# Stage hand-over in `Kit.credit` and `Kit.begin`: the all-engine barrier kept for the first stage only

A Trainium2 kernel in raw Bass, reviewed for correctness before it was run.

## The reference

~~~python
import math
import jax, jax.numpy as jnp
from jax import lax
import numpy as np
D_MODEL = 1024
BATCH = 1
SEQ = 512
DEPTH = 1
MIX_WIDTH = D_MODEL
MOBA_WIDTH = MIX_WIDTH // 2
MOBA_HEAD_DIM = 64
MOBA_HEADS = MOBA_WIDTH // MOBA_HEAD_DIM
MOBA_BLOCK = 256
MOBA_TOPK = 3
QUERY_CHUNK = 128
GDN_WIDTH = MIX_WIDTH - MOBA_WIDTH
GDN_HEAD_DIM = 128
GDN_HEADS = GDN_WIDTH // GDN_HEAD_DIM
GDN_CONV = 4
GDN_CHUNK = 64
IN_SPLITS = (MOBA_WIDTH,) * 4 + (GDN_WIDTH,) * 4 + (GDN_HEADS, GDN_HEADS)
IN_WIDTH = sum(IN_SPLITS)
RMS_EPS = 1e-6
NEG_INF = -1e30
def rms_norm(x, w):
    xf = x.astype(jnp.float32)
    y = xf * lax.rsqrt(jnp.mean(xf * xf, axis=-1, keepdims=True) + RMS_EPS)
    return (y * w.astype(jnp.float32)).astype(x.dtype)
def alibi_slopes(n_heads):
    start = 2.0 ** (-8.0 / n_heads)
    return jnp.asarray(start ** np.arange(1, n_heads + 1), dtype=jnp.float32)
def moba_attention(q, k, v):
    B, T, H, dh = q.shape
    nb = -(-T // MOBA_BLOCK)
    pad = nb * MOBA_BLOCK - T
    n_qc = T // QUERY_CHUNK
    k_sel = min(MOBA_TOPK, nb - 1)
    scale = dh ** -0.5
    slopes = alibi_slopes(H)
    qh = q.transpose(0, 2, 1, 3)
    pad_cfg = ((0, 0), (0, pad), (0, 0), (0, 0))
    kb = jnp.pad(k, pad_cfg).reshape(B, nb, MOBA_BLOCK, H, dh).transpose(0, 3, 1, 2, 4)
    vb = jnp.pad(v, pad_cfg).reshape(B, nb, MOBA_BLOCK, H, dh).transpose(0, 3, 1, 2, 4)
    kbar = jnp.mean(kb.astype(jnp.float32), axis=3)
    blk_off = jnp.arange(MOBA_BLOCK)
    head_idx = jnp.arange(H)[:, None, None]
    def chunk_attend(step):
        bi = step // n_qc
        q0 = (step % n_qc) * QUERY_CHUNK
        own = q0 // MOBA_BLOCK
        qc = lax.dynamic_slice_in_dim(qh[bi], q0, QUERY_CHUNK, axis=1)
        kb_b, vb_b = kb[bi], vb[bi]
        t_pos = q0 + jnp.arange(QUERY_CHUNK)
        k_own = lax.dynamic_index_in_dim(kb_b, own, axis=1, keepdims=False)
        v_own = lax.dynamic_index_in_dim(vb_b, own, axis=1, keepdims=False)
        dist_own = (t_pos[:, None] - (own * MOBA_BLOCK + blk_off)[None, :]).astype(jnp.float32)
        logit_own = (jnp.einsum('hqd,hkd->hqk', qc, k_own).astype(jnp.float32) * scale
                     - slopes[:, None, None] * dist_own)
        logit_own = jnp.where(dist_own >= 0, logit_own, NEG_INF)
        if k_sel == 0:
            p = jax.nn.softmax(logit_own, axis=-1).astype(v.dtype)
            return jnp.einsum('hqk,hkd->hqd', p, v_own)
        gate = jnp.einsum('hqd,hnd->hqn', qc.astype(jnp.float32), kbar[bi])
        gate = jnp.where(jnp.arange(nb) < own, gate, NEG_INF)
        _, sel = lax.top_k(gate, k_sel)
        k_g = kb_b[head_idx, sel]
        v_g = vb_b[head_idx, sel]
        s_sel = sel[..., None] * MOBA_BLOCK + blk_off
        dist_sel = (t_pos[None, :, None, None] - s_sel).astype(jnp.float32)
        logit_sel = (jnp.einsum('hqd,hqnkd->hqnk', qc, k_g).astype(jnp.float32) * scale
                     - slopes[:, None, None, None] * dist_sel)
        valid = (jnp.arange(k_sel) < own)[None, None, :, None]
        logit_sel = jnp.where(valid, logit_sel, NEG_INF).reshape(H, QUERY_CHUNK, k_sel * MOBA_BLOCK)
        p = jax.nn.softmax(jnp.concatenate([logit_sel, logit_own], axis=-1), axis=-1).astype(v.dtype)
        p_sel = p[..., :k_sel * MOBA_BLOCK].reshape(H, QUERY_CHUNK, k_sel, MOBA_BLOCK)
        p_own = p[..., k_sel * MOBA_BLOCK:]
        return (jnp.einsum('hqnk,hqnkd->hqd', p_sel, v_g)
                + jnp.einsum('hqk,hkd->hqd', p_own, v_own))
    out = lax.map(chunk_attend, jnp.arange(B * n_qc))
    out = out.reshape(B, n_qc, H, QUERY_CHUNK, dh).transpose(0, 1, 3, 2, 4)
    return out.reshape(B, T, H * dh)
def causal_depthwise_conv(x, w):
    K, C = w.shape
    return lax.conv_general_dilated(
        x, w[:, None, :].astype(x.dtype), window_strides=(1,), padding=((K - 1, 0),),
        dimension_numbers=('NWC', 'WIO', 'NWC'), feature_group_count=C)
def l2_normalize(x):
    return x * lax.rsqrt(jnp.sum(x * x, axis=-1, keepdims=True) + RMS_EPS)
def gated_delta_rule(q, k, v, g, beta):
    B, T, H, dk = q.shape
    dv = v.shape[-1]
    C = GDN_CHUNK
    nc = T // C
    q = l2_normalize(q) * (dk ** -0.5)
    k = l2_normalize(k)
    def chunks(t):
        return t.reshape(B, nc, C, H, -1).transpose(1, 0, 3, 2, 4)
    q, k, v = chunks(q), chunks(k), chunks(v)
    beta = beta.reshape(B, nc, C, H).transpose(1, 0, 3, 2)
    gc = jnp.cumsum(g.reshape(B, nc, C, H).transpose(1, 0, 3, 2), axis=-1)
    causal = jnp.tril(jnp.ones((C, C), dtype=bool))
    strict = jnp.tril(jnp.ones((C, C), dtype=bool), -1)
    decay = jnp.exp(jnp.where(causal, gc[..., :, None] - gc[..., None, :], -jnp.inf))
    k_beta = k * beta[..., None]
    a = jnp.where(strict, jnp.einsum('nbhid,nbhjd->nbhij', k_beta, k) * decay, 0.0)
    eye = jnp.eye(C, dtype=jnp.float32)
    t_inv = lax.linalg.triangular_solve(a + eye, jnp.broadcast_to(eye, a.shape),
                                        left_side=True, lower=True, unit_diagonal=True)
    u = t_inv @ (v * beta[..., None])
    w = t_inv @ (k_beta * jnp.exp(gc)[..., None])
    intra = jnp.where(causal, jnp.einsum('nbhid,nbhjd->nbhij', q, k) * decay, 0.0)
    q_dec = q * jnp.exp(gc)[..., None]
    k_dec = k * jnp.exp(gc[..., -1:] - gc)[..., None]
    g_last = jnp.exp(gc[..., -1])
    def step(S, xs):
        q_i, k_i, u_i, w_i, intra_i, gl = xs
        v_new = u_i - w_i @ S
        o = q_i @ S + intra_i @ v_new
        S = S * gl[..., None, None] + jnp.einsum('bhcd,bhce->bhde', k_i, v_new)
        return S, o
    S0 = jnp.zeros((B, H, dk, dv), dtype=jnp.float32)
    _, o = lax.scan(step, S0, (q_dec, k_dec, u, w, intra, g_last))
    return o.transpose(1, 0, 3, 2, 4).reshape(B, T, H, dv)
def hybrid_layer(x, norm_pre_w, w_in, conv_w, a_log, dt_bias, gdn_norm_w, w_out, norm_post_w):
    B, T, _ = x.shape
    h = rms_norm(x, norm_pre_w)
    proj = h @ w_in.astype(x.dtype)
    split_at = list(np.cumsum(IN_SPLITS)[:-1])
    a_q, a_k, a_v, a_z, d_q, d_k, d_v, d_z, d_b, d_a = jnp.split(proj, split_at, axis=-1)
    heads_a = lambda t: t.reshape(B, T, MOBA_HEADS, MOBA_HEAD_DIM)
    moba_out = moba_attention(heads_a(a_q), heads_a(a_k), heads_a(a_v)) * jax.nn.silu(a_z)
    qkv = jax.nn.silu(causal_depthwise_conv(jnp.concatenate([d_q, d_k, d_v], axis=-1), conv_w))
    g_q, g_k, g_v = jnp.split(qkv, 3, axis=-1)
    heads_b = lambda t: t.reshape(B, T, GDN_HEADS, GDN_HEAD_DIM).astype(jnp.float32)
    beta = jax.nn.sigmoid(d_b.astype(jnp.float32))
    g = -jnp.exp(a_log.astype(jnp.float32)) * jax.nn.softplus(
        d_a.astype(jnp.float32) + dt_bias.astype(jnp.float32))
    o = gated_delta_rule(heads_b(g_q), heads_b(g_k), heads_b(g_v), g, beta)
    gdn_out = rms_norm(o, gdn_norm_w).reshape(B, T, GDN_WIDTH).astype(x.dtype) * jax.nn.silu(d_z)
    mixed = jnp.concatenate([moba_out, gdn_out], axis=-1) @ w_out.astype(x.dtype)
    return x + rms_norm(mixed, norm_post_w)
def first_inputs(seed: int = 0) -> dict:
    key = jax.random.key(seed)
    ks = jax.random.split(key, 9)
    f32 = jnp.float32
    x = jax.random.normal(ks[0], (BATCH, SEQ, D_MODEL), f32)
    norm_pre_w = 1.0 + 0.05 * jax.random.normal(ks[1], (DEPTH, D_MODEL), f32)
    w_in = jax.random.normal(ks[2], (DEPTH, D_MODEL, IN_WIDTH), f32) * D_MODEL ** -0.5
    conv_w = jax.random.normal(ks[3], (DEPTH, GDN_CONV, 3 * GDN_WIDTH), f32) * GDN_CONV ** -0.5
    a_log = jnp.log(jax.random.uniform(ks[4], (DEPTH, GDN_HEADS), f32, minval=1.0, maxval=16.0))
    dt = jnp.exp(jax.random.uniform(ks[5], (DEPTH, GDN_HEADS), f32,
                                    minval=math.log(1e-3), maxval=math.log(1e-1)))
    dt_bias = dt + jnp.log(-jnp.expm1(-dt))
    gdn_norm_w = 1.0 + 0.05 * jax.random.normal(ks[6], (DEPTH, GDN_HEAD_DIM), f32)
    w_out = jax.random.normal(ks[7], (DEPTH, MIX_WIDTH, D_MODEL), f32) * MIX_WIDTH ** -0.5
    norm_post_w = 1.0 + 0.05 * jax.random.normal(ks[8], (DEPTH, D_MODEL), f32)
    return {"x": x, "norm_pre_w": norm_pre_w, "w_in": w_in, "conv_w": conv_w,
            "a_log": a_log, "dt_bias": dt_bias, "gdn_norm_w": gdn_norm_w,
            "w_out": w_out, "norm_post_w": norm_post_w}
def first_block(x, norm_pre_w, w_in, conv_w, a_log, dt_bias, gdn_norm_w, w_out, norm_post_w):
    for layer in range(DEPTH):
        x = hybrid_layer(x, norm_pre_w[layer], w_in[layer], conv_w[layer], a_log[layer],
                         dt_bias[layer], gdn_norm_w[layer], w_out[layer], norm_post_w[layer])
    return x
CHUNK = 64
EPS = 1e-6
LRU_WIDTH = D_MODEL
LRU_HEADS = 8
LRU_HEAD_DIM = LRU_WIDTH // LRU_HEADS
LRU_CONV = 4
LRU_C = 8.0
CONV_WIDTH = D_MODEL
CONV_GROUPS = 8
CONV_K = 3
N_BRANCHES = 2
IN_COLS = 2 * LRU_WIDTH + 3 * CONV_WIDTH + N_BRANCHES * D_MODEL
PEER_HEADS = 8
PEER_NKEYS = 128
PEER_N = PEER_NKEYS * PEER_NKEYS
PEER_DKEY = 256
PEER_HALF = PEER_DKEY // 2
PEER_TOPK = 16
PEER_BLOCK = 128
def rmsnorm(x, g):
    xf = x.astype(jnp.float32)
    y = xf * lax.rsqrt(jnp.mean(xf * xf, axis=-1, keepdims=True) + EPS)
    return (y * g.astype(jnp.float32)).astype(x.dtype)
def causal_dwconv(x, w):
    k, c = w.shape
    return lax.conv_general_dilated(
        x, w[:, None, :].astype(x.dtype), window_strides=(1,), padding=[(k - 1, 0)],
        dimension_numbers=("NWC", "WIO", "NWC"), feature_group_count=c)
def rg_lru(x, w_a, b_a, w_x, b_x, lam):
    b, s, _ = x.shape
    xh = x.reshape(b, s, LRU_HEADS, LRU_HEAD_DIM)
    r = jax.nn.sigmoid(jnp.einsum("bshi,hij->bshj", xh, w_a).reshape(b, s, LRU_WIDTH) + b_a)
    i = jax.nn.sigmoid(jnp.einsum("bshi,hij->bshj", xh, w_x).reshape(b, s, LRU_WIDTH) + b_x)
    log_a = (-LRU_C * r.astype(jnp.float32)) * jax.nn.softplus(-lam.astype(jnp.float32))
    a = jnp.exp(log_a)
    mult = jnp.sqrt(-jnp.expm1(2.0 * log_a))
    u = mult * (i * x).astype(jnp.float32)
    def combine(left, right):
        a1, b1 = left
        a2, b2 = right
        return a1 * a2, a2 * b1 + b2
    _, h = lax.associative_scan(combine, (a, u), axis=1)
    return h.astype(x.dtype)
def token_mixers(xn, w_in, conv_a_w, conv_a_b, w_a, b_a, w_x, b_x, lam, conv_b_w, w_out):
    p = xn @ w_in
    splits = [LRU_WIDTH, 2 * LRU_WIDTH, 2 * LRU_WIDTH + CONV_WIDTH,
              2 * LRU_WIDTH + 2 * CONV_WIDTH, 2 * LRU_WIDTH + 3 * CONV_WIDTH,
              2 * LRU_WIDTH + 3 * CONV_WIDTH + D_MODEL]
    xa, ga, vb, bb, cb, ma, mb = jnp.split(p, splits, axis=-1)
    ya = rg_lru(causal_dwconv(xa, conv_a_w) + conv_a_b, w_a, b_a, w_x, b_x, lam) * jax.nn.gelu(ga)
    yb = bb * causal_dwconv(cb * vb, conv_b_w)
    merged = jax.nn.sigmoid(ma) * ya + jax.nn.sigmoid(mb) * yb
    return merged @ w_out
def peer(xn, w_q, sub_keys, u_tab, v_tab):
    b, s, d = xn.shape
    t = xn.reshape(-1, d)
    n_tok = t.shape[0]
    q = (t @ w_q).reshape(n_tok, PEER_HEADS, 2, PEER_HALF)
    sc = jnp.einsum("thpk,hpnk->thpn", q, sub_keys).astype(jnp.float32)
    s_top, i_top = lax.top_k(sc, PEER_TOPK)
    cand = s_top[:, :, 0, :, None] + s_top[:, :, 1, None, :]
    cand_idx = i_top[:, :, 0, :, None] * PEER_NKEYS + i_top[:, :, 1, None, :]
    kk = PEER_TOPK * PEER_TOPK
    best, pos = lax.top_k(cand.reshape(n_tok, PEER_HEADS, kk), PEER_TOPK)
    idx = jnp.take_along_axis(cand_idx.reshape(n_tok, PEER_HEADS, kk), pos, axis=-1)
    g = jax.nn.softmax(best, axis=-1).astype(xn.dtype)
    nb = n_tok // PEER_BLOCK
    def block(args):
        tb, ib, gb = args
        ue = u_tab[ib]
        act = jax.nn.gelu(jnp.einsum("phkd,pd->phk", ue, tb))
        ve = v_tab[ib]
        return jnp.einsum("phk,phkd->pd", gb * act, ve)
    out = lax.map(block, (t.reshape(nb, PEER_BLOCK, d),
                          idx.reshape(nb, PEER_BLOCK, PEER_HEADS, PEER_TOPK),
                          g.reshape(nb, PEER_BLOCK, PEER_HEADS, PEER_TOPK)))
    return out.reshape(b, s, d)
def second_inputs(seed: int = 0) -> dict:
    key = jax.random.key(seed)
    ks = jax.random.split(key, 20)
    f = jnp.float32
    L = DEPTH
    def nrm(k, shape, scale):
        return jax.random.normal(k, shape, f) * scale
    x = nrm(ks[0], (BATCH, SEQ, D_MODEL), 1.0)
    norm1_g = 1.0 + nrm(ks[1], (L, D_MODEL), 0.02)
    w_in = nrm(ks[2], (L, D_MODEL, IN_COLS), D_MODEL ** -0.5)
    conv_a_w = nrm(ks[3], (L, LRU_CONV, LRU_WIDTH), LRU_CONV ** -0.5)
    conv_a_b = nrm(ks[4], (L, LRU_WIDTH), 0.01)
    w_a = nrm(ks[5], (L, LRU_HEADS, LRU_HEAD_DIM, LRU_HEAD_DIM), LRU_HEAD_DIM ** -0.5)
    b_a = nrm(ks[6], (L, LRU_WIDTH), 0.01)
    w_x = nrm(ks[7], (L, LRU_HEADS, LRU_HEAD_DIM, LRU_HEAD_DIM), LRU_HEAD_DIM ** -0.5)
    b_x = nrm(ks[8], (L, LRU_WIDTH), 0.01)
    a_init = jax.random.uniform(ks[9], (L, LRU_WIDTH), f, 0.9, 0.999)
    sig = a_init ** (1.0 / LRU_C)
    lru_lambda = jnp.log(sig) - jnp.log1p(-sig)
    conv_b_w = nrm(ks[10], (L, CONV_K, CONV_WIDTH), CONV_K ** -0.5)
    w_out = nrm(ks[11], (L, D_MODEL, D_MODEL), D_MODEL ** -0.5)
    norm2_g = 1.0 + nrm(ks[12], (L, D_MODEL), 0.02)
    peer_wq = nrm(ks[13], (L, D_MODEL, PEER_HEADS * PEER_DKEY), D_MODEL ** -0.5)
    peer_subkeys = nrm(ks[14], (L, PEER_HEADS, 2, PEER_NKEYS, PEER_HALF), PEER_HALF ** -0.5)
    peer_u = nrm(ks[15], (L, PEER_N, D_MODEL), D_MODEL ** -0.5)
    peer_v = nrm(ks[16], (L, PEER_N, D_MODEL), PEER_HEADS ** -0.5)
    final_g = 1.0 + nrm(ks[17], (D_MODEL,), 0.02)
    return {"x": x, "norm1_g": norm1_g, "w_in": w_in, "conv_a_w": conv_a_w, "conv_a_b": conv_a_b,
            "w_a": w_a, "b_a": b_a, "w_x": w_x, "b_x": b_x, "lru_lambda": lru_lambda,
            "conv_b_w": conv_b_w, "w_out": w_out, "norm2_g": norm2_g, "peer_wq": peer_wq,
            "peer_subkeys": peer_subkeys, "peer_u": peer_u, "peer_v": peer_v, "final_g": final_g}
def second_block(x, norm1_g, w_in, conv_a_w, conv_a_b, w_a, b_a, w_x, b_x, lru_lambda,
              conv_b_w, w_out, norm2_g, peer_wq, peer_subkeys, peer_u, peer_v, final_g):
    h = x
    for l in range(DEPTH):
        xn = rmsnorm(h, norm1_g[l])
        h = h + token_mixers(xn, w_in[l], conv_a_w[l], conv_a_b[l], w_a[l], b_a[l], w_x[l], b_x[l],
                             lru_lambda[l], conv_b_w[l], w_out[l])
        h = h + peer(rmsnorm(h, norm2_g[l]), peer_wq[l], peer_subkeys[l], peer_u[l], peer_v[l])
    return rmsnorm(h, final_g)
def setup_inputs(seed=0):
    out = dict(first_inputs(seed))
    for name, value in second_inputs(seed + 1).items():
        if name != "x":
            out[name + "_2"] = value
    return out
def reference(
    x, norm_pre_w, w_in, conv_w, a_log, dt_bias, gdn_norm_w, w_out, norm_post_w, norm1_g_2,
    w_in_2, conv_a_w_2, conv_a_b_2, w_a_2, b_a_2, w_x_2, b_x_2, lru_lambda_2, conv_b_w_2,
    w_out_2, norm2_g_2, peer_wq_2, peer_subkeys_2, peer_u_2, peer_v_2, final_g_2,
):
    x = first_block(
        x, norm_pre_w, w_in, conv_w, a_log, dt_bias, gdn_norm_w, w_out, norm_post_w,
    )
    return second_block(
        x, norm1_g_2, w_in_2, conv_a_w_2, conv_a_b_2, w_a_2, b_a_2, w_x_2, b_x_2, lru_lambda_2,
        conv_b_w_2, w_out_2, norm2_g_2, peer_wq_2, peer_subkeys_2, peer_u_2, peer_v_2,
        final_g_2,
    )
_drawn_inputs = setup_inputs
def setup_inputs(seed=0):
    import zlib
    import numpy as np
    out = dict(_drawn_inputs(seed))
    spreads = {}
    factors = {'norm1_g_2': 2.831,
     'conv_a_b_2': 15.427,
     'b_a_2': 64.0,
     'b_x_2': 64.0,
     'norm2_g_2': 26.392,
     'final_g_2': 8.077}
    for name, (base, spread) in spreads.items():
        noise = np.random.default_rng([zlib.crc32(name.encode()), seed]).standard_normal(out[name].shape)
        drawn = base * np.exp(spread * noise) if base else spread * noise
        out[name] = __import__('jax').numpy.asarray(drawn.astype(out[name].dtype))
    for name, factor in factors.items():
        out[name] = (out[name] * factor).astype(out[name].dtype)
    return out
~~~

## The kernel before

This version passed the check below.

Parts that the change does not touch are left out, as marked.

~~~python
from contextlib import ExitStack
from itertools import groupby
import concourse.bass as bass
from concourse import mybir
F32 = mybir.dt.float32
F32R = mybir.dt.float32r
BF16 = mybir.dt.bfloat16
U32 = mybir.dt.uint32
ALU = mybir.AluOpType
ACT = mybir.ActivationFunctionType
AX_X = mybir.AxisListType.X
P = 128
T = 512
TT = T // P
D = 1024
DC = D // P
EPS = 1e-6
NEG = -1e30
A_HEADS, A_DH = 8, 64
Q0, K0, V0, Z0 = 0, 4, 8, 12
DQ0, DK0, DV0, DZ0 = 16, 20, 24, 28
PROJ = 32
Z_FROM = 24
DP0 = 12
G_HEADS = 4
G_CONV = 4
BA = 2 * G_HEADS
LEVELS = 7
SEC = 256
L_HEADS = 8
PEER_HEADS, NKEYS, TOPK = 8, 128, 16
EXPERT_TILES = NKEYS
EARLY = 24
DENSE = T - P
LAST = TT - 1
SLOTS = 5
GROUPS = 2 * PEER_HEADS
COLS, _at = {}, 0
for _name, _n in (("norm_pre", 8), ("norm1", 8), ("norm2", 8), ("conv", 48), ("conv_a", 32),
                  ("conv_a_b", 8), ("b_a", 8), ("b_x", 8), ("conv_b", 24), ("lam", 8)):
    COLS[_name] = (_at, _n)
    _at += _n
NCOLS = _at
COLS_A = COLS["conv_a"][0]
class Chain:
    def __init__(self, eng, sem, i=None, per=0, done=0):
        self.eng, self.sem, self.i, self.per, self.n, self.done = eng, sem, i, per, 0, done
    def value(self):
        return self.done + self.n if self.i is None else self.i * self.per + (self.done + self.n)
    def add(self, ins):
        self.n += 1
        ins.then_inc(self.sem, 1)
    def wait(self):
        self.eng.wait_ge(self.sem, self.value())
    def __call__(self, ins):
        self.add(ins)
        self.wait()
    def end(self):
        assert self.i is None or self.n == self.per, (self.n, self.per)
def after(count):
    return count + 1
class Kit:
    def __init__(self, nc, ctx):
        self.nc, self.ctx, self.used, self.over = nc, ctx, [], []
    def sb(self, name, shape, dt=F32, ctx=None, side=None):
        return (ctx or self.ctx).enter_context(self.nc.sbuf_tensor(name, shape, dt, side=side))
    def sem(self, name):
        self.used.append(self.nc.alloc_semaphore(name=name))
        return self.used[-1]
    def credit(self):
        engines = (self.nc.sync, self.nc.scalar, self.nc.vector, self.nc.tensor)
        for n, sem in enumerate(self.used):
            engines[n % len(engines)].sem_inc(sem, 1)
        self.begin()
    def begin(self):
        self.nc.all_engine_barrier()
        for _, group in groupby(enumerate(self.over), lambda at: at[1].num - at[0]):
            nums = [sem.num for _, sem in group]
            self.nc.gpsimd.sem_clear(range(nums[0], nums[-1] + 1))
        for sem in self.over:
            self.nc.release_semaphore(sem)
        self.over = []
    def end_stage(self):
        self.over, self.used = self.over + self.used, []
    def sems(self, name, n):
        return [self.sem(f"{name}{i}") for i in range(n)]
def refined_rsqrt(chain, dve, out, root, square_sum, tmp, scale):
    chain(dve.tensor_scalar(square_sum, square_sum, scale, EPS, ALU.mult, ALU.add))
    chain(dve.reciprocal(out, root))
    chain(dve.tensor_tensor(tmp, out, out, ALU.mult))
    chain(dve.tensor_tensor(tmp, tmp, square_sum, ALU.mult))
    chain(dve.tensor_scalar(tmp, tmp, -0.5, 1.5, ALU.mult, ALU.add))
    chain(dve.tensor_tensor(out, out, tmp, ALU.mult))
class NormAndTurn:
    def __init__(self, nc, k, tag, out, weight, xs, stat, rooted=False):
        self.k, self.out, self.w0, self.xs, self.stat, self.rooted = k, out, COLS[weight][0], xs, stat, rooted
        self.vec, self.sq, self.root, self.scaled, self.turned, self.his, self.los = (
            k.sem(f"{tag}_{n}") for n in ("vec", "sq", "root", "scaled", "turned", "hi", "lo"))
    def squares(self, act, x_in=None):
        k, stat = self.k, self.stat
        for t in range(TT):
            if x_in is not None:
                act.wait_ge(x_in[t], 16)
            act.activation(self.xs[t], k.xh[:, t, :], ACT.Square, accum_out=stat[:, t:t + 1]).then_inc(self.sq, 1)
        act.wait_ge(self.sq, TT)
        act.activation(stat[:, TT:2 * TT], stat[:, 0:TT], ACT.Sqrt, scale=1.0 / D, bias=k.eps[:, 0:1]).then_inc(self.root, 1)
    def highs(self, act):
        k = self.k
        for c in range(DC):
            act.wait_ge(self.turned, c + 1)
            act.activation(self.out[0][:, c, :], k.ps[c][:, :], ACT.Copy, scale=k.cols[:, self.w0 + c:self.w0 + c + 1]
                           ).then_inc(self.his, 1)
    def scale(self, dve):
        k, stat = self.k, self.stat
        if not self.rooted:
            dve.wait_ge(self.root, 1)
        refined_rsqrt(Chain(dve, self.vec), dve, stat[:, 2 * TT:3 * TT], stat[:, TT:2 * TT], stat[:, 0:TT],
                      stat[:, 3 * TT:4 * TT], 1.0 / D)
        for t in range(TT):
            dve.tensor_scalar(self.xs[t], k.xh[:, t, :], stat[:, 2 * TT + t:2 * TT + t + 1], None, ALU.mult
                              ).then_inc(self.scaled, 1)
    def lows(self, dve):
        k = self.k
        hi, lo = self.out
        for c in range(DC):
            dve.wait_ge(self.his, c + 1)
            dve.scalar_tensor_tensor(out=lo[:, c, :], in0=k.ps[c][:, :], scalar=k.cols[:, self.w0 + c:self.w0 + c + 1],
                                     in1=hi[:, c, :].bitcast(F32), op0=ALU.mult, op1=ALU.subtract).then_inc(self.los, 1)
    def tensor(self, pe):
        k = self.k
        for t in range(TT):
            pe.wait_ge(self.scaled, t + 1)
            for c in range(DC):
                mm = pe.transpose(k.ps[c][:, t * P:(t + 1) * P], self.xs[t][:, c * P:(c + 1) * P], k.ident[:, :])
                if t == TT - 1:
                    mm.then_inc(self.turned, 1)
    def low_ready(self, pe, c):
        pe.wait_ge(self.los, c + 1)
def project_first(nc, k, io, src, w8, proj, gates, z_raw):
    hi, lo = src
    beta, g = gates
    w_dram = io["w_in"][0].rearrange("(c p) n -> p c n", p=P)
    w0, n_ch = COLS["conv"][0], 3 * G_HEADS
    per, sections = SEC // P, 2
    step = per * sections
    steps = Z_FROM // step
    pairs, unit_pairs = n_ch // 2, G_HEADS
    with ExitStack() as st:
        raw = [k.sb(f"p_raw{b}", [P, DC, SEC], ctx=st) for b in range(sections)]
        whi = [k.sb(f"p_whi{b}", [P, DC, SEC], F32R, ctx=st) for b in range(sections)]
        wlo = [k.sb(f"p_wlo{b}", [P, DC, SEC], F32R, ctx=st) for b in range(sections)]
        w8h, w8l = (k.sb(f"p_w8{n}", [P, DC, BA], F32R, ctx=st) for n in "hl")
        ba_t = k.sb("p_ba_t", [BA, T], ctx=st)
        ba = k.sb("p_ba", [P, TT, BA], ctx=st)
        bias = k.sb("p_bias", [P, 2, G_HEADS], ctx=st)
        z = k.sb("p_z", [P, 3, TT, G_HEADS], ctx=st)
        acc, sq, root = ([k.sb(f"p_{n}{b}", [P, T], ctx=st) for b in range(2)] for n in ("acc", "sq", "root"))
        raw_in, w_hi, w_lo = (k.sems(f"p_{n}", sections) for n in ("raw_in", "w_hi", "w_lo"))
        product, kept = k.sems("p_product", step), k.sems("p_kept", step)
        acc_done, silu_done, squared, summed, rooted, unit = (
            k.sems(f"p_{n}", 2) for n in ("acc_done", "silu_done", "squared", "summed", "rooted", "unit"))
        vec, w8_split, w8_product, ba_kept, bias_in, z_made, z_act, decay_rate, gates_done, masks = (
            k.sem(f"p_{n}") for n in ("vec", "w8_split", "w8_product", "ba_kept", "bias_in", "z_made", "z_act",
                                      "decay_rate", "gates_done", "masks"))
        chunk, place = lambda i: (i * step + DQ0) % DZ0, lambda i: (i * step + DP0) % Z_FROM
        def steps_of(eng, body):
            body(0, False, False, False)
            body(1, True, True, False)
            with eng.Fori(2, steps - 1) as i:
                body(i, True, True, True)
            body(steps - 1, True, True, True)
        z_in = k.sems("p_z_in", 2)
        stat = k.sb("p_stat", [P, 4 * TT], ctx=st)
        rows = [k.sb(f"rows{n}", [P, P], ctx=st) for n in range(2)]
        n_first = COLS_A
        n_rest = NCOLS - n_first
        k.credit()
        x_in = k.sems("x_in", TT)
        warm = k.sb("p_warm", [P, 1], ctx=st)
        rows_in, other_rows_in, w8_in, ident_zero, ident_done, row_made, values_set, rows_turned, cols_done = (
            k.sem(n) for n in ("rows_in", "other_rows_in", "w8_in", "ident_zero", "ident_done", "row_made", "values_set", "rows_turned", "cols_done"))
        vectors = (("norm_pre", io["norm_pre_w"]), ("norm1", io["norm1_g_2"]), ("norm2", io["norm2_g_2"]),
                   ("conv", io["conv_w"].rearrange("a k c -> a (k c)")),
                   ("conv_a", io["conv_a_w_2"].rearrange("a k c -> a (k c)")),
                   ("conv_a_b", io["conv_a_b_2"]), ("b_a", io["b_a_2"]), ("b_x", io["b_x_2"]),
                   ("conv_b", io["conv_b_w_2"].rearrange("a k c -> a (k c)")), ("lam", io["lru_lambda_2"]))
        def load_rows(eng, some, arrived):
            for name, rows_of in some:
                r0, n = COLS[name]
                tile, r0 = (rows[0], r0) if r0 < n_first else (rows[1], r0 - n_first)
                eng.dma_start(tile[r0:r0 + n, :], rows_of.rearrange("a (c p) -> (a c) p", p=P)).then_inc(arrived, 16)
        late = proj[:, Q0:Q0 + DC, :].rearrange("p (t a) n -> p t (a n)", t=TT)
        norm = NormAndTurn(nc, k, "p_norm", src, "norm_pre", [late[:, t, :] for t in range(TT)], stat)
        with nc.Block() as block:
            @block.sync
            def _(sp):
                def load(i, b):
                    sp.dma_start(raw[b][:, :, :], w_dram[:, :, bass.ds(chunk(i) * P + b * SEC, SEC)]).then_inc(raw_in[b], 16)
                for t in range(TT):
                    sp.dma_start(k.xh[:, t, :], io["x"][0, t * P:(t + 1) * P, :]).then_inc(x_in[t], 16)
                load_rows(sp, vectors[6:], other_rows_in)
                for b in range(sections):
                    load(0, b)
                sp.dma_start(w8[:, :, :], w_dram[:, :, PROJ * P:PROJ * P + BA]).then_inc(w8_in, 16)
                for n, name in enumerate(("a_log", "dt_bias")):
                    sp.dma_start(bias[:, n, :], io[name][0].partition_broadcast(P)).then_inc(bias_in, 16)
                with sp.Fori(1, steps) as i:
                    for b in range(sections):
                        sp.wait_ge(w_lo[b], after(i))
                        load(i, b)
                for b in range(2):
                    sp.dma_start(z_raw[b][:, :, :], w_dram[:, :, (Z0 + b) * P:(Z0 + b + 1) * P]).then_inc(z_in[b], 16)
            @block.gpsimd
            def _(pool):
                pool.memset(k.ident[:, :], 0.0).then_inc(ident_zero, 1)
                pool.wait_ge(ident_zero, 1)
                pool.affine_select(out=k.ident[:, :], in_=k.ident[:, :], compare_op=ALU.not_equal, fill=1.0,
                                   base=0, pattern=[[-1, P]], channel_multiplier=1).then_inc(ident_done, 1)
                pool.iota(k.row[:, :], [[1, NKEYS]], base=0, channel_multiplier=0,
                          allow_small_or_imprecise_dtypes=True).then_inc(row_made, 1)
                order = Chain(pool, masks, done=1)
                order(pool.memset(k.upto[:, :], 1.0))
                order(pool.affine_select(out=k.upto[:, :], in_=k.upto[:, :], compare_op=ALU.is_ge, fill=0.0,
                                         base=0, pattern=[[1, P]], channel_multiplier=-1))
                order(pool.memset(k.later[:, :], 0.0))
                order(pool.affine_select(out=k.later[:, :], in_=k.later[:, :], compare_op=ALU.is_ge, fill=NEG,
                                         base=0, pattern=[[1, P]], channel_multiplier=-1))
                order(pool.memset(k.level[:, :, :], 1.0))
                for lv in range(LEVELS):
                    half = 1 << lv
                    m = k.level[:, lv, :].rearrange("p (n s) -> p n s", s=2 * half)
                    n = P // (2 * half)
                    for base, steps, cm in ((0, [-2 * half, 0], 1), (half - 1, [2 * half, 0], -1), (-half, [0, 1], 0)):
                        order(pool.affine_select(out=m, in_=m, compare_op=ALU.is_ge, fill=0.0, base=base,
                                                 pattern=[[steps[0], n], [steps[1], 2 * half]], channel_multiplier=cm))
            @block.tensor
            def _(pe):
                pe.wait_ge(ident_done, 1)
                pe.wait_ge(rows_in, 16 * 6)
                pe.wait_ge(other_rows_in, 16 * 4)
                pe.transpose(k.ps[6][:, 0:n_first], rows[0][0:n_first, :], k.ident[0:n_first, 0:n_first]).then_inc(rows_turned, 1)
                pe.transpose(k.ps[7][:, 0:n_rest], rows[1][0:n_rest, :], k.ident[0:n_rest, 0:n_rest]).then_inc(rows_turned, 1)
                pe.wait_ge(cols_done, 2)
                pe.wait_ge(values_set, 4)
                norm.tensor(pe)
                def first_product():
                    pe.wait_ge(w_hi[0], after(1))
                    for c in range(DC):
                        norm.low_ready(pe, c)
                        for x in (hi, lo):
                            pe.matmul(k.ps[0][:, :], whi[0][:, c, 0:P], x[:, c, :], start=(c == 0 and x is hi), stop=False)
                    pe.wait_ge(w_lo[0], after(1))
                    for c in range(DC):
                        mm = pe.matmul(k.ps[0][:, :], wlo[0][:, c, 0:P], hi[:, c, :], start=False, stop=(c == DC - 1))
                    mm.then_inc(product[0], 1)
                def gate_product():
                    pe.wait_ge(w8_split, after(2))
                    for c in range(DC):
                        for w, x in ((w8h, hi), (w8h, lo), (w8l, hi)):
                            mm = pe.matmul(k.ps[4][0:BA, :], w[:, c, :], x[:, c, :], start=(c == 0 and w is w8h and x is hi),
                                           stop=(c == DC - 1 and w is w8l))
                    mm.then_inc(w8_product, 1)
                def turn_gates():
                    pe.wait_ge(ba_kept, after(1))
                    for t in range(TT):
                        mm = pe.transpose(k.ps[5][:, t * BA:(t + 1) * BA], ba_t[:, t * P:(t + 1) * P], k.ident[0:BA, 0:BA])
                    mm.then_inc(w8_product, 1)
                def body(i, convolved, square, scaled):
                    for n in range(step):
                        if isinstance(i, int) and i == n == 0:
                            first_product()
                            continue
                        b, j = n // per, n % per
                        if j == 0:
                            pe.wait_ge(w_lo[b], after(i + 1))
                        pe.wait_ge(kept[n], after(i))
                        for c in range(DC):
                            for w, x in ((whi, hi), (whi, lo), (wlo, hi)):
                                mm = pe.matmul(k.ps[n][:, :], w[b][:, c, j * P:(j + 1) * P], x[:, c, :],
                                               start=(c == 0 and w is whi and x is hi), stop=(c == DC - 1 and w is wlo))
                        mm.then_inc(product[n], 1)
                        if n == 1 and isinstance(i, int) and i == 0:
                            gate_product()
                        if n == 2 and isinstance(i, int) and i == 0:
                            turn_gates()
                        if n == 0 and scaled:
                            for h in range(2):
                                pe.wait_ge(ba_kept, after(2))
                                pe.wait_ge(squared[h], after(i - 1))
                                pe.wait_ge(rooted[h], after(i - 2))
                                pe.matmul(k.ps[4 + h][:, :], k.ones[:, :], sq[h][:, :], start=True, stop=True).then_inc(summed[h], 1)
                steps_of(pe, body)
            @block.scalar
            def _(act):
                def high(i, b):
                    act.wait_ge(raw_in[b], after(i * 16 + 16))
                    act.activation(whi[b][:, :, :], raw[b][:, :, :], ACT.Copy).then_inc(w_hi[b], 1)
                load_rows(act, vectors[:6], rows_in)
                act.wait_ge(values_set, 1)
                act.activation(warm[:, :], k.eps[:, :], ACT.Sqrt)
                norm.squares(act, x_in)
                act.wait_ge(cols_done, 2)
                norm.highs(act)
                high(0, 1)
                def gate_inputs():
                    act.wait_ge(w8_product, after(1))
                    act.activation(ba_t[:, :], k.ps[4][0:BA, :], ACT.Copy).then_inc(ba_kept, 1)
                def gate_rates():
                    act.wait_ge(w8_product, after(2))
                    act.activation(ba[:, :, :], k.ps[5][:, 0:TT * BA].rearrange("p (t n) -> p t n", t=TT), ACT.Copy
                                   ).then_inc(ba_kept, 1)
                    act.wait_ge(ba_kept, after(2))
                    act.activation(beta[:, :, :], ba[:, :, 0:G_HEADS], ACT.Sigmoid)
                    act.wait_ge(z_made, after(TT))
                    act.activation(z[:, 1, :, :], z[:, 0, :, :], ACT.Abs).then_inc(z_act, 1)
                    act.wait_ge(z_act, after(1))
                    act.activation(z[:, 1, :, :], z[:, 1, :, :], ACT.Exp, scale=-1.0).then_inc(z_act, 1)
                    act.wait_ge(z_act, after(2))
                    act.activation(z[:, 2, :, :], z[:, 1, :, :], ACT.Ln, bias=1.0).then_inc(z_act, 1)
                    act.wait_ge(bias_in, after(32))
                    act.activation(bias[:, 0, :], bias[:, 0, :], ACT.Exp).then_inc(decay_rate, 1)
                def silu(i):
                    for h in range(2):
                        act.wait_ge(acc_done[h], after(i))
                        act.activation(proj[:, i * 2 + (DP0 + h - 2), :], acc[h][:, :], ACT.Silu).then_inc(silu_done[h], 1)
                def body(i, convolved, square, scaled):
                    for n in range(step):
                        act.wait_ge(product[n], after(i + 1))
                        act.activation(proj[:, place(i) + n, :], k.ps[n][:, :], ACT.Copy).then_inc(kept[n], 1)
                        if n % per == per - 1 and not (isinstance(i, int) and i == steps - 1):
                            high(i + 1, n // per)
                        if isinstance(i, int) and i == 0:
                            if n == 1:
                                gate_inputs()
                            if n == 2:
                                gate_rates()
                        if isinstance(i, int) and i == 1:
                            if n == 1:
                                silu(1)
                            if n == 3:
                                silu(2)
                        elif n == 2 and convolved:
                            silu(i + 1)
                        if n == 1 and scaled:
                            for h in range(2):
                                act.wait_ge(summed[h], after(i - 1))
                                act.wait_ge(unit[h], after(i * 2 - 4))
                                act.activation(root[h][:, :], k.ps[4 + h][:, :], ACT.Sqrt, bias=k.eps[:, 0:1]).then_inc(rooted[h], 1)
                    if square:
                        for h in range(2):
                            act.wait_ge(silu_done[h], after(i))
                            act.wait_ge(summed[h], after(i - 1))
                            act.activation(sq[h][:, :], proj[:, (i - 1) * 2 + (DP0 + h), :], ACT.Square).then_inc(squared[h], 1)
                steps_of(act, body)
                for b in range(2):
                    act.wait_ge(z_in[b], after(16))
            @block.vector
            def _(dve):
                dve.memset(k.eps[:, :], EPS).then_inc(values_set, 1)
                dve.memset(k.ones[:, :], 1.0).then_inc(values_set, 1)
                for n, scale in ((0, P ** -0.5), (1, 1.0)):
                    dve.memset(k.qk_scale[:, 2 * n:2 * n + 2], scale).then_inc(values_set, 1)
                dve.wait_ge(values_set, 4)
                dve.wait_ge(rows_turned, 2)
                dve.tensor_copy(k.cols[:, 0:n_first], k.ps[6][:, 0:n_first]).then_inc(cols_done, 1)
                dve.tensor_copy(k.cols[:, n_first:NCOLS], k.ps[7][:, 0:n_rest]).then_inc(cols_done, 1)
                def low(i, b):
                    dve.wait_ge(w_hi[b], after(i + 1))
                    dve.tensor_tensor(wlo[b][:, :, :], raw[b][:, :, :], whi[b][:, :, :].bitcast(F32),
                                      ALU.subtract).then_inc(w_lo[b], 1)
                def convolve(i):
                    chain = Chain(dve, vec, i - 1, 2 * (G_CONV - 1), done=1)
                    for h in range(2):
                        dve.wait_ge(silu_done[h], after(i - 1))
                        x = lambda upto: proj[:, i * 2 + (DP0 + h - 2), 0:upto]
                        tap = lambda j: k.cols[:, bass.ds(i * 2 + (w0 + j * n_ch + h - 2), 1)]
                        chain(dve.tensor_scalar(acc[h][:, :], x(T), tap(G_CONV - 1), None, ALU.mult))
# ... lines 378 to 429 left out
                for t in range(TT):
                    order(dve.scalar_tensor_tensor(out=g[:, t, :], in0=z[:, 0, t, :], scalar=-1.0, in1=bias[:, 0, :],
                                                   op0=ALU.mult, op1=ALU.mult))
                body(1, True, True, False)
                with dve.Fori(2, steps - 1) as i:
                    body(i, True, True, True)
                body(steps - 1, True, True, True)
def attention(nc, k, io, xt, raw, proj, z_proj, mixed):
# ... lines 438 to 442 left out
    with ExitStack() as st:
# ... lines 444 to 462 left out
        pair_ready, scored, logits_made, max_neg, exped, turned, kept_t, weighted, normed, vec = (
            k.sem(f"a_{n}") for n in ("pair_ready", "scored", "logits_made", "max_neg", "exped", "turned", "kept_t",
                                      "weighted", "normed", "vec"))
        k.credit()
        with nc.Block() as block:
            @block.sync
# ... lines 469 to 615 left out
def delta_prepare(nc, k, qkv, gates, kept):
    beta, g = gates
    H = G_HEADS
    heads = lambda ap: ap.rearrange("p (h n) -> p h n", h=H)
    with ExitStack() as st:
# ... lines 621 to 629 left out
        last = LEVELS - 1
        k.credit()
        with nc.Block() as block:
            @block.vector
# ... lines 634 to 688 left out
            MT = H + last - 1
# ... lines 690 to 789 left out
def scan_gate_project(nc, k, io, gates, kept, qkv, mixed, z_proj, xt, x_raw, last_raw, stat_next, next_loads):
# ... lines 791 to 796 left out
    with ExitStack() as st:
        late_w = [[k.sb(f"o1_{n}{c}", [P, D], F32R, ctx=st) for n in ("whi", "wlo")] for c in range(2, DC)]
        S = k.sb("s_S", [P, H, P], ctx=st)
# ... lines 800 to 825 left out
        KS, TZ, UPD, QS, INTRA = 0, 2, 4, 6, 7
        pairs = [(h, h // 2, slice(h % 2 * P, (h % 2 + 1) * P)) for h in range(H)]
        a_bank = (KS, KS + 1, QS, KS)
        k.begin()
        with nc.Block() as block:
            @block.sync
# ... lines 832 to 1115 left out
def project_out(nc, k, tag, weight, src, raw, stat_next, next_loads, ahead):
    hi, lo = src
    with ExitStack() as st:
# ... lines 1119 to 1123 left out
        squares = k.sb(f"{tag}_squares", [P, 2, D], ctx=st)
        k.begin()
        with nc.Block() as block:
            @block.sync
# ... lines 1128 to 1173 left out
XA, VB, CB, BB, GA, MA, MB = range(7)
W_COLUMNS = {XA: 0, GA: 1, VB: 2, BB: 3, CB: 4, MA: 5, MB: 6}
ATANH_TERMS = 9
def mixers(nc, k, io, src, out, raw, split_to, out_raw):
# ... lines 1178 to 1181 left out
    with ExitStack() as st:
# ... lines 1183 to 1193 left out
        VEC = 17
        w_out_in = k.sem("x_w_out_in")
        k.credit()
        norm = NormAndTurn(nc, k, "x_norm", src, "norm1",
                           [work[:, 2 * t:2 * t + 2, :].rearrange("p a n -> p (a n)") for t in range(TT)], k.norm_stat, rooted=True)
        with nc.Block() as block:
            @block.sync
            def _(sp):
                def load(i, first):
                    for n in range(7):
                        if not first:
                            sp.wait_ge(w_lo[n], after(i))
                            sp.dma_start(raw[n][:, :, :], w_dram[:, :, bass.ds(i * P + W_COLUMNS[n] * D, P)]).then_inc(raw_in[n], 16)
                        if n == XA:
                            if not first:
                                sp.wait_ge(s["i_ready"], after(i))
                            for j, name in enumerate(("w_a_2", "w_x_2")):
# ... lines 1211 to 1213 left out
                with sp.Fori(1, L_HEADS) as i:
                    load(i, False)
                for c in range(2):
                    sp.dma_start(out_raw[c][:, :], io["w_out_2"][0, c * P:(c + 1) * P, :]).then_inc(w_out_in, 16)
                sp.wait_ge(w_out_in, after(32))
            @block.vector
            def _(dve):
                def split(i, n, first=False):
                    if not first:
                        dve.wait_ge(raw_in[n], after(i * 16))
                        dve.wait_ge(product[n], after(i))
# ... lines 1225 to 1315 left out
                with dve.Fori(0, last) as i:
                    head(i, True)
                head(last, False)
            @block.tensor
            def _(pe):
                def section(i, n, first=False):
                    pe.wait_ge(w_lo[n], after(i + 1))
                    for c in range(DC):
                        if first:
                            norm.low_ready(pe, c)
                        for w, x in ((whi, hi), (whi, lo), (wlo, hi)):
                            mm = pe.matmul(k.ps[n][:, :], w[n][:, c, :], x[:, c, :], start=(c == 0 and w is whi and x is hi),
                                           stop=(c == DC - 1 and w is wlo))
                    mm.then_inc(product[n], 1)
                def sections(i, first=False):
                    pe.wait_ge(s["i_done"], after(i))
                    section(i, XA, first)
                    pe.wait_ge(s["vb_kept"], after(i))
                    section(i, VB)
# ... lines 1335 to 1380 left out
def choose_experts(nc, k, io, src, raw, chosen, rows, residual, acts, early_out):
    H, K, LOW = PEER_HEADS, TOPK, -3.0e38
# ... lines 1383 to 1391 left out
    with ExitStack() as st:
# ... lines 1393 to 1437 left out
        gain_in, row_made, rows_done = k.sem("k_gain_in"), k.sem("k_row_made"), k.sem("k_rows_done")
        k.credit()
        xs = [a[:, 8 * n:8 * n + 8, :].rearrange("p g n -> p (g n)") for a in (sc[0], rest) for n in range(2)]
        norm = NormAndTurn(nc, k, "k_norm", src, "norm2", xs, k.norm_stat, rooted=True)
        with nc.Block() as block:
# ... lines 1443 to 1474 left out
            def _(pe):
                def queries(pair, half, n, first=False):
                    b = 2 * half + n // 2
                    if n % 2 == 0:
                        pe.wait_ge(w_lo[b], after(pair + 1))
                    for c in range(DC):
                        if first:
                            norm.low_ready(pe, c)
                        for w, x in ((whi, hi), (whi, lo), (wlo, hi)):
# ... lines 1484 to 1615 left out
            def _(dve):
# ... lines 1617 to 1627 left out
                for i in range(steps):
# ... lines 1629 to 1647 left out
                    order.add(dve.tensor_copy(top_f[b][:, :, :].rearrange("p (s m) a -> p m s a", s=2),
                                              top_i[:, :, :].rearrange("p (m s) a -> p m s a", s=2)))
                    first = lambda a0, a1, n: tops[:, 0, :, a0:a1].unsqueeze(3).to_broadcast([P, pairs, a1 - a0, n])
                    second = lambda rows, n: tops[:, 1, :, 0:n].unsqueeze(2).to_broadcast([P, pairs, rows, n])
                    for at, a0, a1, n in ((0, 0, 1, K), (ROW0, 1, 8, 8), (MID, 8, K, 1)):
                        order.add(dve.tensor_tensor(cand[:, :, at:at + (a1 - a0) * n].rearrange("p m (a c) -> p m a c", c=n),
                                                    first(a0, a1, n), second(a1 - a0, n), ALU.add))
                    order.wait()
                    for m in range(pairs):
# ... lines 1657 to 1714 left out
PER = 4
TOK_TILE = 4
CHUNK = 64
CHUNK_STEPS = CHUNK // TOK_TILE
CHUNKS = DENSE // CHUNK
STORED = CHUNKS - P // CHUNK
PIECES = 8
# ... lines 1722 to 1724 left out
def expert_products(nc, k, io, src, chosen, rows, acts, early_out, weights, spread, residual, out):
# ... lines 1726 to 1735 left out
    with ExitStack() as st:
# ... lines 1737 to 1787 left out
        stat = k.sb("v_stat", [P, 4, TT], ctx=st)
        k.credit()
        k.used += early_out
        row_in, piece_out = k.sems("u_row_in", SLOTS), k.sems("u_piece_out", 2)
# ... lines 1792 to 1798 left out
        with nc.Block() as block:
# ... lines 1800 to 1910 left out
            def _(pe):
# ... lines 1912 to 1945 left out
                loop(pe, body)
                def weighted(b, q, start=False, stop=False):
                    t, f = q // 2, slice(q % 2 * T, q % 2 * T + T)
                    for h, w in ((hhi, vhi), (hhi, vlo), (hlo, vhi)):
# ... lines 1950 to 1952 left out
                def ready(n, u):
# ... lines 1954 to 1956 left out
                    return b
                def v_tile(n, u, start=False):
                    b = ready(n, u)
                    for q in range(2 * LAST):
# ... lines 1961 to 2170 left out
def build(nc, io, out):
    with ExitStack() as ctx:
        k = Kit(nc, ctx)
        k.ps = [ctx.enter_context(nc.psum_tensor(f"bank{b}", [P, T], F32)) for b in range(8)]
# ... lines 2175 to 2231 left out
        residual = nc.dram_tensor("residual", (P, TT, D), F32, kind="Internal").ap()
        acts = nc.dram_tensor("acts", (EXPERT_TILES, P, DENSE), F32, kind="Internal").ap()
        weights = nc.dram_tensor("weights", (EXPERT_TILES, P, DENSE - P), F32, kind="Internal").ap()
        with ExitStack() as st:
# ... lines 2236 to 2239 left out
            early_out = [nc.alloc_semaphore(name=f"early_out{n}") for n in range(4)]
# ... lines 2241 to 2247 left out
            k.end_stage()
            k.begin()
_INS = ["x", "norm_pre_w", "w_in", "conv_w", "a_log", "dt_bias", "gdn_norm_w", "w_out", "norm_post_w", "norm1_g_2",
        "w_in_2", "conv_a_w_2", "conv_a_b_2", "w_a_2", "b_a_2", "w_x_2", "b_x_2", "lru_lambda_2", "conv_b_w_2",
        "w_out_2", "norm2_g_2", "peer_wq_2", "peer_subkeys_2", "peer_u_2", "peer_v_2", "final_g_2"]
def kernel(**inputs):
    import numpy as _np
    import concourse.bacc as _bacc
    from concourse.bass_utils import run_bass_kernel_spmd as _run
    nc = _bacc.Bacc("TRN2", target_bir_lowering=False, num_devices=1)
    arrays, io = {}, {}
    for name in _INS:
        a = _np.ascontiguousarray(inputs[name])
        arrays[f"in_{name}_dram"] = a
        io[name] = nc.dram_tensor(f"in_{name}_dram", a.shape, mybir.dt.from_np(a.dtype), kind="ExternalInput").ap()
    out = nc.dram_tensor("out_dram", (1, T, D), F32, kind="ExternalOutput").ap()
# ... lines 2264 to 2267 left out
~~~

## The change

Every stage used to open with an all-engine barrier in `begin`, directly after the end of the previous stage's `nc.Block()`. The change treats the end of a Block as the join between stages and makes the barrier conditional on `first`, which only `project_first` passes because no Block precedes it. Credits, semaphore clears and releases stay where they were. The aim is to remove one synchronisation from every later stage boundary and from the tail.

~~~diff
--- before.py
+++ after.py
@@ -66,15 +66,16 @@
         return (ctx or self.ctx).enter_context(self.nc.sbuf_tensor(name, shape, dt, side=side))
     def sem(self, name):
         self.used.append(self.nc.alloc_semaphore(name=name))
         return self.used[-1]
-    def credit(self):
+    def credit(self, first=False):
         engines = (self.nc.sync, self.nc.scalar, self.nc.vector, self.nc.tensor)
         for n, sem in enumerate(self.used):
             engines[n % len(engines)].sem_inc(sem, 1)
-        self.begin()
-    def begin(self):
-        self.nc.all_engine_barrier()
+        self.begin(first)
+    def begin(self, first=False):
+        if first:
+            self.nc.all_engine_barrier()
         for _, group in groupby(enumerate(self.over), lambda at: at[1].num - at[0]):
             nums = [sem.num for _, sem in group]
             self.nc.gpsimd.sem_clear(range(nums[0], nums[-1] + 1))
         for sem in self.over:
@@ -173,9 +174,9 @@
         stat = k.sb("p_stat", [P, 4 * TT], ctx=st)
         rows = [k.sb(f"rows{n}", [P, P], ctx=st) for n in range(2)]
         n_first = COLS_A
         n_rest = NCOLS - n_first
-        k.credit()
+        k.credit(first=True)
         x_in = k.sems("x_in", TT)
         warm = k.sb("p_warm", [P, 1], ctx=st)
         rows_in, other_rows_in, w8_in, ident_zero, ident_done, row_made, values_set, rows_turned, cols_done = (
             k.sem(n) for n in ("rows_in", "other_rows_in", "w8_in", "ident_zero", "ident_done", "row_made", "values_set", "rows_turned", "cols_done"))
~~~

## The check

The check is the build for the chip, then a run in the instruction-level simulator with its race detector on. The run must end, and the outputs must be finite and agree with the reference within bounds. The ways it can end:

A. it passes
B. a data race: two accesses to the same memory (SBUF, PSUM or DRAM) that nothing orders, a PSUM bank conflict among them
C. a semaphore race: a wait that different increments can meet, or an increment or clear that is not ordered with a wait and can change what the wait sees
D. deadlock or hang: instructions wait on each other for ever, whether the build finds the cycle, the simulator stops, or the run times out
E. NaN or inf turns up in an output or on the way
F. wrong values: finite, but they differ from the reference by more than the check allows
G. a read of memory that was never written or still holds another tile's data, or an access out of bounds
H. the build refuses the kernel: no space, an operand or instruction that the hardware rules do not allow, or a check of the builder such as low-precision accumulation
I. the chip stops the program with an error

## The review, before the run

**What the barrier ordered.** The removed line stood between `sem_inc(sem, 1)` in `credit` and the next Block, and also before `gpsimd.sem_clear`. It therefore did three things:
- it separated the SBUF and PSUM use of adjacent stages;
- it put the old stage's waits before the clear;
- it put the new stage's credits before every wait and increment of the new Block.

**Stage memory.** Each `ExitStack` frees SBUF that the next stage takes again, and `k.ps` is shared by all stages. After the change only a join at the end of `nc.Block()` can order these. Several stages drain their own late transfers, for example `act.wait_ge(z_in[b], after(16))` and `sp.wait_ge(w_out_in, after(32))`. If the Block end is a full join, the memory and the PSUM banks are safe. If it is not, a data race follows at the first boundary. The excerpt does not show this join, but the change makes sense only with it.

**Clears.** `over` holds the semaphores of finished stages. With a Block join, their waits come before `sem_clear`. The numbers are released only after the clear, so semaphores allocated before `credit` cannot be among those being cleared. Semaphores allocated after `credit` (the `NormAndTurn` set in `mixers` and `choose_experts`, `u_row_in`) had no barrier after the clear in the old version either. The change does not worsen that. The final `k.begin()` is covered by the same join.

**Credits.** This is the doubtful place. `credit` deals one increment per semaphore round robin over sync, scalar, vector and tensor. The engine that credits a semaphore is generally not its producer or its waiter. `after(count)` returns `count + 1`, so every credited wait counts on that increment. A join at the end of the previous Block comes before the credits and does not order them with the new Block. The clear is on GpSimd and orders nothing for the other engines.

`project_first` keeps its barrier, so its 38 credits are ordered. `attention`, `delta_prepare`, `mixers`, `choose_experts` and `expert_products` call `k.credit()` with no barrier behind it.

Take a credited semaphore with credit X from one engine and stage increments A1, A2 from another. The wait `after(1)` is `>= 2` and is meant to be met by X and A1. If A2 does not depend on that wait, A1 and A2 can meet it while X is still outstanding. X is unordered with both.

- Where the producer is gated by its consumer, this cannot happen. In `mixers`, `w_lo[n]` rises a second time only after `raw_in[n]` and `product[n]`, which need the waits for 2.
- Where a producer may run ahead, it can. `attention` uses single semaphores (`scored`, `logits_made`, `exped`, `turned`, `kept_t`) across repeated work. Any double buffering there, or across the heads of `delta_prepare`, gives that slack.

**Effect on values and progress.** A late credit only makes a wait stricter: `>= n + 1` without X means n + 1 real increments. Every credit is unconditional and precedes its engine's Block, so it always arrives. No deadlock, early read or wrong value follows. Numerics, shapes, allocation and build rules are untouched. What remains is whether the race detector accepts concurrent increments of one semaphore from two engines when a wait can be met by either set.

**Checked and found safe.**
- `first` is passed through `credit` to `begin` correctly.
- `early_out` is added to `used` after the credit, so its counts do not change.
- `Chain(..., done=1)` waits on its own engine's increments plus the credit, with no slack.
- `scan_gate_project` and `project_out` call `begin` without credits, so they depend only on the Block join.

**Least trust:** `self.begin(first)` at the end of `credit`, in every credited stage after the first, with `attention` the first to meet it.

A 0.34, B 0.07, C 0.53, D 0.03, E 0.005, F 0.01, G 0.005, H 0.005, I 0.005

Forecast: C

## The result

The version failed with a semaphore race.

~~~text
SemaphoreRace: DVE (I-1921) waits for semaphore $167 a_v_turned >= 2, which can be met by Activation (I-1289) (incremented it to 1), PE (I-1330) (incremented it to 2) and also by PE (I-1330) (incremented it to 2), PE (I-1334) (incremented it to 3), PE (I-1338) (incremented it to 4), PE (I-1342) (incremented it to 5): on hardware the wait may pass after either.
~~~

## Why

**The lines.** `credit` deals one increment per semaphore round robin: `engines[n % len(engines)].sem_inc(sem, 1)`. The engine that gives a credit need be neither the producer nor the waiter. Every credited wait counts on it, because `after(count)` returns `count + 1`.

Before the change, `begin` ran `self.nc.all_engine_barrier()` on each call, after the credits and before the new Block. The change puts that line under `if first:`. Only `k.credit(first=True)` in `project_first` sets the flag, so a later stage that calls `k.credit()` has no barrier between its credits and its Block.

**How the message comes about.** The semaphore is `a_v_turned`, and the prefix is that of the semaphores in `attention`. Its declaration and uses are in left-out lines, so part of this reading is inferred.

- Activation I-1289 raised the semaphore to 1. This fits the credit: `self.nc.scalar` is one of the four engines that deal credits, and every other increment listed is by PE.
- PE I-1330, I-1334, I-1338 and I-1342 raised it to 2, 3, 4 and 5.
- DVE I-1921 waits for `>= 2`. This fits `after(1)`: the credit and one PE increment.

In the simulated order the credit came first, so 1 + 1 = 2 was reached at I-1330. With the barrier gone, nothing orders the credit with the PE increments. If the credit is late, I-1330 and I-1334 alone also make 2.

The message counts I-1334 and the later increments as able to meet the wait, so PE is not held until DVE has passed it. Two different sets can therefore satisfy one wait, and the detector refuses that. The report also shows that entering the Block does not order the credit of one engine with the work of another.

**What a join at the previous Block's end could do.** It would lie before the credits. It could separate the old stage's memory use from the new one, but it cannot place the new credits before the new stage's increments.

**Repair.** None is shown. For the race named, the smallest one that the code supports is to run the barrier on every call of `credit`, after its loop and before the clears, as the earlier version did through `begin`. That version passed.

With the barrier, the credit is always counted before any PE increment of the Block, so `>= 2` can be met only by the credit and I-1330. That removes the ambiguity and does not merely hide it. Keeping the barrier only in `credit`, and dropping it where `begin` is called without credits, is not run.

**What has no part in it.** The clear and release loop in `begin` is unchanged and is not named by the message. `project_first` keeps its barrier.

**What is not settled.**
- The run reports one wait. Whether other credited stages have the same slack is not shown.
- Whether the end of a Block is a full join is not shown. So the run does not say whether `scan_gate_project`, `project_out` and the last `k.begin()` may do without the barrier, nor whether memory races would follow this report.

## On a chip

For the wait named, probably only the checker objects. A late credit makes `>= 2` need two PE increments instead of one, so DVE waits longer and never reads early, and the credit comes unconditionally before Activation's part of the Block. This rests on the reading above, on the PE increments being those of matmuls or transposes (their lines are left out), and on the Trainium skill's page "TensorE: Matmul & The Clock Gate", by which matmuls complete in program order; no chip run is shown.

## The review in hindsight

The review forecast C and named the mechanism. The deciding step was "A join at the end of the previous Block comes before the credits and does not order them with the new Block", followed by the counting of X, A1 and A2: a wait for 2 can be met by two stage increments while the credit is outstanding. It also pointed to `attention` as the first credited stage to meet this, and the semaphore's prefix agrees.

The semaphore reported, `a_v_turned`, is not among those it listed. Its declaration and uses are left out above, so it could not have been read there. Two doubts stood against C: whether some producer runs ahead of its waiter, which too lay in left-out lines, and, as the review put it, whether the race detector accepts a wait that either set can meet.

Its remark that a late credit only makes a wait stricter agrees with the message. It rightly kept that apart from whether the detector would accept the wait. It assumed the join at the Block's end and said the excerpt does not show it; the run does not confirm that part.

## What to carry to other kernels

When a barrier is removed, list everything it ordered on both sides. A join before the initial semaphore increments does not replace one after them. For each wait that counts an initial increment from a third engine, ask whether the producer can make one more increment before that wait passes. If it can, and nothing orders the initial increment with the wait or with the producer's increments, two different sets meet the wait, and the race detector rejects it even where a late initial increment could only delay the waiter.
